# A change to a kernel

A Trainium2 kernel in Tile. Each change is traced through the code before it is run; then its result is given, and at the end why.

## The inputs

From the reference program:

~~~python
D_MODEL = 1024
BATCH = 1
SEQ = 512
DEPTH = 1
EPS = 1e-6
A_GROUPS = 8
A_GROUP_DIM = D_MODEL // A_GROUPS
A_WIDTH = A_GROUPS * A_GROUP_DIM
CHUNK = 128
B_HEADS = 8
B_HEAD_DIM = D_MODEL // 16
B_V_DIM = 2 * B_HEAD_DIM
QK_WIDTH = B_HEADS * 2 * B_HEAD_DIM
B_WIDTH = B_HEADS * B_V_DIM
Q_BLOCK = 128
IN_COLS = 2 * A_WIDTH + 2 * QK_WIDTH + B_WIDTH
N_GROUPS = 4
EXPERTS_PER_GROUP = 8
N_EXPERTS = N_GROUPS * EXPERTS_PER_GROUP
TOP_K = 2
D_EXPERT = D_MODEL // 4
MOE_BLOCK = 128
CHUNK_2 = 64
SB_BLOCK = 128
DN_HEADS = 4
DN_DK = 128
DN_DV = 128
DN_CONV = 4
SB_HEADS = 8
SB_DH = 64
DN_WIDTH = DN_HEADS * DN_DV
SB_WIDTH = SB_HEADS * SB_DH
N_BRANCH = 2
A_QKV1 = 2 * DN_HEADS * DN_DK + DN_WIDTH
A_Z1 = A_QKV1 + DN_WIDTH
A_B1 = A_Z1 + DN_HEADS
A_A1 = A_B1 + DN_HEADS
B_QKV1 = A_A1 + 3 * SB_WIDTH
B_Z1 = B_QKV1 + SB_WIDTH
G1 = B_Z1 + N_BRANCH * D_MODEL
PROJ_WIDTH = G1
_drawn_inputs = setup_inputs
def setup_inputs(seed=0):
    out = dict(first_inputs(seed))
    for name, value in second_inputs(seed + 1).items():
        if name != "x":
            out[name + "_2"] = value
    return out
def setup_inputs(seed=0):
    import zlib
    import numpy as np
    out = dict(_drawn_inputs(seed))
    spreads = {}
    factors = {'v_norm_g': 3.841,
     'b_s': 3.051,
     'q_norm_g': 4.395,
     'k_norm_g': 2.943,
     'lambda_k1': 5.281,
     'lambda_q2': 5.657,
     'sub_norm_g': 4.047,
     'b_gate': 3.865,
     'b_rg': 6.009,
     'b_re': 4.889,
     'norm_gain_2': 5.877,
     'b_gate_2': 8.0,
     'dn_out_gain_2': 8.0,
     'sb_q_gain_2': 8.0,
     'sb_k_gain_2': 8.0}
    for name, (base, spread) in spreads.items():
        noise = np.random.default_rng([zlib.crc32(name.encode()), seed]).standard_normal(out[name].shape)
        drawn = base * np.exp(spread * noise) if base else spread * noise
        out[name] = __import__('jax').numpy.asarray(drawn.astype(out[name].dtype))
    for name, factor in factors.items():
        out[name] = (out[name] * factor).astype(out[name].dtype)
    return out
~~~

## The kernel

This version passes the check below. Parts that the changes do not touch are left out, as marked.

~~~python
import math
from contextlib import ExitStack, contextmanager, nullcontext
import concourse.bass as bass
import concourse.tile as tile
from concourse import mybir
from concourse._compat import with_exitstack
from concourse.masks import make_identity
F = mybir.dt.float32
R = mybir.dt.float32r
I32 = mybir.dt.int32
BF = mybir.dt.bfloat16
AF = mybir.ActivationFunctionType
OP = mybir.AluOpType
AX = mybir.AxisListType
PSUM = bass.MemoryType.PSUM
P = 128
# ... lines 17 to 23 left out
    K.tc.cur_priority = value
    yield
    K.tc.cur_priority = old
def rsqrt_newton(K, out, src, scale, n, tag):
# ... lines 28 to 31 left out
    eng.tensor_scalar(v, src, scale, EPS, op0=OP.mult, op1=OP.add)
    ti = t.bitcast(I32)
    eng.tensor_scalar(ti, v.bitcast(I32), 1, None, op0=OP.logical_shift_right)
    eng.tensor_scalar(y.bitcast(I32), ti, -1.0, float(0x5F3759DF), op0=OP.mult, op1=OP.add)
    for it in range(3):
        eng.scalar_tensor_tensor(t, y, -0.5, y, op0=OP.mult, op1=OP.mult)
        eng.tensor_mul(t, t, v)
        last = eng.scalar_tensor_tensor(out if it == 2 else y, t, 1.5, y, op0=OP.add, op1=OP.mult)
    return last
def split_scaled(K, H, L, src, gain):
    K.nc.scalar.activation(H, src, AF.Copy, scale=gain)
    return K.nc.vector.scalar_tensor_tensor(L, src, gain, H.bitcast(F), op0=OP.mult, op1=OP.subtract)
def split_plain(K, H, L, src, eng=None):
    with K.tc.issue_after(K.h_after.ins) if K.h_after is not None else nullcontext():
        K.last_h = K.nc.scalar.copy(H, src)
    return (eng or K.nc.vector).tensor_sub(L, src, H.bitcast(F))
def load_w(K, W, n0, width, nk, name, hook=None):
    parts = []
    for q in range(0, nk, 4):
        raw = K.wp.tile([P, 4, width], F, name=f"raw_{name}_{q}", tag="raw", bufs=K.nraw)
        with K.tc.issue_after(K.load_after.ins) if K.load_after is not None else nullcontext():
            K.nc.sync.dma_start(raw, W[q * P:(q + 4) * P, n0:n0 + width].rearrange("(c p) n -> p c n", p=P))
        parts.append(raw)
        if q == 0 and hook is not None:
            hook()
    return parts
def dense(K, xs, W, n0, nk, evac, name, stationary="x", width=512, hook=None):
# ... lines 59 to 93 left out
def row_rms(K, src, out, name, both=False):
    nc = K.nc
    ss = K.sm.tile([P, 4, 2], F, name=f"ss_{name}", tag="ss")
    for t in range(4):
        for half in range(2):
            junk = K.sp.tile([P, 512], F, name=f"junk_{name}_{half}_{t}", tag=("junk", "jo")[half if both else 0],
                             bufs=(2, 1)[half if both else 0])
            if both and half:
                nc.vector.tensor_tensor_reduce(out=junk, in0=src[half][:, t], in1=src[half][:, t], op0=OP.mult, op1=OP.add,
# ... lines 103 to 108 left out
def const_cols(K, I, name, entries, dma):
    nc = K.nc
    rows = K.cp.tile([P, P], F, name=f"crows_{name}", tag="crows")
    cols = K.cp.tile([P, P], F, name=f"ccols_{name}")
# ... lines 113 to 118 left out
        K.c_off[key] = (cols, off)
# ... lines 120 to 123 left out
def consts_early(K, I):
    K.ident = K.cp.tile([P, P], F, name="ident")
    make_identity(K.nc, K.ident)
    K.c_off = {}
# ... lines 128 to 130 left out
    K.cc = colf
    const_cols(K, I, "a", [("g1", I["norm1_g"][0].rearrange("(c p) -> c p", p=P))], K.nc.scalar)
def consts(K, I):
# ... lines 134 to 136 left out
    const_cols(K, I, "b", [
        ("gq", I["q_norm_g"]), ("gk", I["k_norm_g"]), ("gsub", I["sub_norm_g"]), ("gv", I["v_norm_g"][0]),
        ("bg", seg("b_gate")), ("g2", seg("norm2_g")), ("g3", seg("norm_gain_2")), ("bg2", seg("b_gate_2")),
        ("gdn", I["dn_out_gain_2"]), ("cw", I["conv_w_2"][0].rearrange("k (c p) -> (k c) p", p=P)),
# ... lines 141 to 144 left out
def alibi(K):
# ... lines 146 to 148 left out
    base = K.cp.tile([P, 512], F, name="alibi")
# ... lines 150 to 153 left out
def neg_lambda(K, I):
    nc = K.nc
    lamv = K.sp.tile([P, 4, 64], F, name="lamv", tag="junk", bufs=2)
    for j, nm in enumerate(("lambda_q1", "lambda_k1", "lambda_q2", "lambda_k2")):
# ... lines 158 to 161 left out
    nc.vector.tensor_reduce(ls, lp, axis=AX.X, op=OP.add)
    nc.scalar.activation(ls, ls, AF.Exp)
    K.alog = K.cp.tile([P, 2, 4], F, name="alog")
    for j, nm in enumerate(("a_log_2", "dt_bias_2")):
        nc.sync.dma_start(K.alog[:, j], I[nm].to_broadcast((P, 4)))
    nc.scalar.activation(K.alog[:, 0], K.alog[:, 0], AF.Exp)
    nlam = K.sm.tile([P, 1], F, name="nlam")
    nc.vector.scalar_tensor_tensor(nlam, ls[:, 1:2], -0.2, ls[:, 0:1], op0=OP.add, op1=OP.subtract)
    return nlam
def first_attention(K, I, hs, filler):
# ... lines 172 to 174 left out
    def load_half(hh):
        tok = {}
        ssq = {}
        for nm, n0 in (("q", 2048), ("k", 3072)):
            T = K.t8.tile([P, 4, 512], F, name=f"{nm}tok{hh}", tag="t8")
            ss = K.sm.tile([P, 4, 8], F, name=f"ss{nm}{hh}")
            def ev(t, acc, T=T, ss=ss, nm=nm):
# ... lines 182 to 184 left out
                nc.vector.tensor_reduce(ss[:, t], junk.rearrange("p (g d) -> p g d", d=64), axis=AX.X, op=OP.add)
# ... lines 186 to 192 left out
            for t in range(4):
                v = T[:, t].rearrange("p (g d) -> p g d", d=64)
                nc.vector.tensor_mul(v, v, r[:, 8 * t:8 * t + 8].unsqueeze(2).to_broadcast((P, 8, 64)))
            tok[nm] = T
        V = K.t8.tile([P, 4, 512], F, name=f"vtok{hh}", tag="t8")
# ... lines 198 to 204 left out
    def scores(hh, j, Q, Kt):
# ... lines 206 to 208 left out
        for i, (src, g) in enumerate(((Q, "gq"), (Kt, "gk"))):
# ... lines 210 to 219 left out
        for b in range(4):
# ... lines 221 to 223 left out
            for i, (u, w) in enumerate(((0, 2), (0, 3), (1, 2))):
# ... lines 225 to 227 left out
            for c in range(2):
                nc.vector.tensor_tensor_reduce(
                    out=s[:, c, offs[b]:offs[b] + Ln], in0=pss[c][:, :Ln], in1=bias[:, 512 - Ln:],
                    op0=OP.add, op1=OP.max, scale=1.0, scalar=-3.0e38, accum_out=mx[:, b, c:c + 1])
        nc.vector.tensor_scalar_mul(mx, mx, -1.0)
        for b in range(4):
            for c in range(2):
                sl = s[:, c, offs[b]:offs[b] + P * (b + 1)]
                nc.scalar.activation(sl, sl, AF.Exp, bias=mx[:, b, c:c + 1], accum_out=sums[:, c, b:b + 1])
        rec = K.sm.tile([P, 2, 4], F, name=f"rec{h}", tag="rec", bufs=2)
        nc.vector.reciprocal(rec, sums)
# ... lines 239 to 241 left out
    def mix(st, V, O):
        h, cs, s, rec, coef, offs = st
        pso = K.psb.tile([P, 4, P], F, name=f"pso{h}", tag="ob", bufs=1)
        for b in range(4):
            sl = slice(offs[b], offs[b] + P * (b + 1))
            nc.vector.scalar_tensor_tensor(s[:, 0, sl], s[:, 1, sl], coef[:, b:b + 1], s[:, 0, sl],
                                           op0=OP.mult, op1=OP.add)
# ... lines 249 to 258 left out
        nc.vector.tensor_mul(O[:, :, cs], pso, rec[:, 0].unsqueeze(2).to_broadcast((P, 4, P)))
    def finish(hh, O):
        ss = K.sm.tile([P, 4, 4], F, name=f"sso{hh}")
        for t in range(4):
            junk = K.sp.tile([P, 512], F, name=f"jo{hh}{t}", tag="jo", bufs=1)
            nc.scalar.activation(junk, O[:, t], AF.Square)
            nc.vector.tensor_reduce(ss[:, t], junk.rearrange("p (g d) -> p g d", d=P), axis=AX.X, op=OP.add)
        r = K.sm.tile([P, 16], F, name=f"ro{hh}")
        rsqrt_newton(K, r, ss.rearrange("p a b -> p (a b)"), 1.0 / P, 16, f"o{hh}")
        for t in range(4):
            v = O[:, t].rearrange("p (g d) -> p g d", d=P)
            nc.vector.tensor_mul(v, v, r[:, 4 * t:4 * t + 4].unsqueeze(2).to_broadcast((P, 4, P)))
# ... lines 271 to 295 left out
        K.tc.cur_priority = p0 + 20000
        tok = nxt
    return halves, nxt
def gate_values(K, I, hs):
    nc = K.nc
    Vs = []
    for n in range(2):
        V = K.t8.tile([P, 4, 512], F, name=f"va{n}", tag="t8")
        ss = K.sm.tile([P, 4, 4], F, name=f"ssva{n}")
        def ev(t, acc):
# ... lines 306 to 308 left out
            nc.vector.tensor_reduce(ss[:, t], junk.rearrange("p (g d) -> p g d", d=P), axis=AX.X, op=OP.add)
# ... lines 310 to 317 left out
def gating(K, I, hs, Vs):
# ... lines 319 to 331 left out
    for n in range(2):
        z = K.sp.tile([P, 4, 512], F, name=f"z{n}", tag="s", bufs=2)
        for gg in range(4):
# ... lines 335 to 338 left out
            nc.vector.scalar_tensor_tensor(
                z[:, gg].rearrange("p (t s) -> p t s", s=P), ps, K.cc("gv", g),
                wb[:, 1, g:g + 1].to_broadcast((P, 4, P)), op0=OP.mult, op1=OP.add)
# ... lines 342 to 349 left out
def gate_unit(K, hs, Wg, g0, bkey, n, br, pool, tag):
    nc = K.nc
    g = pool.tile([P, 4, 512], F, name=f"g_{bkey}{br}{n}", tag=tag)
    def evg(t, acc):
        with after(K):
            nc.scalar.activation(g[:, t], acc, AF.Tanh, bias=K.cc(bkey, 8 * br + 4 * n + t), scale=0.5)
        nc.vector.tensor_scalar(g[:, t], g[:, t], 0.5, 0.5, op0=OP.mult, op1=OP.add)
# ... lines 357 to 378 left out
def first_block(K, I, dbg):
# ... lines 380 to 388 left out
    K.alibi = alibi(K)
# ... lines 390 to 393 left out
        h.append((K.t8.tile([P, 4, 512], R, name=f"hH{half}", tag="t8"),
                  K.t8.tile([P, 4, 512], R, name=f"hL{half}", tag="t8")))
# ... lines 396 to 402 left out
    for n in range(2):
        m = K.sp.tile([P, 4, 512], F, name=f"m1{n}", tag="s", bufs=2)
        for br, (ys, Wu) in enumerate(((ya, "w_up_a"), (yb, "w_up_b"))):
# ... lines 406 to 410 left out
def out_and_logits(K, I, m, xr):
    nc = K.nc
    wr = K.cp.tile([P, 8, 36], F, name="wr")
    K.br = K.cp.tile([P, 36], F, name="br")
    with K.tc.issue_after(K.sq_last.ins) if m is not None else nullcontext():
# ... lines 416 to 421 left out
    K.g2b = gg[:, 0]
    nc.scalar.dma_start(K.g2b, I["norm2_g"].to_broadcast((P, 1024)))
    G2 = K.t8r.tile([P, 2, 1024], F, name="G2", tag="t8r")
    K.Gs = [G2[:, 0], G2[:, 1], gg[:, 1]]
    for G in K.Gs:
        nc.gpsimd.memset(G, 0.0)
    K.h2d = K.dp.tile([512, 1024], F, name="x1d")
    K.ss2 = K.sm.tile([P, 4, 2], F, name="ss_n2")
    K.pre = {}
    def prefetch(e):
        K.pre[e] = moe_weights(K, I, e)
    x1, K.lgh = [], []
    for n in range(2):
# ... lines 435 to 467 left out
        for t in range(4):
            if n:
                with K.tc.issue_after(rdone.ins):
# ... lines 471 to 473 left out
        K.lgh = lgh
        for q in range(0, 4, 2):
            xg = K.sp.tile([P, 2, 512], F, name=f"x1g{n}{q}", tag="aT", bufs=2)
            nc.gpsimd.tensor_mul(xg, xo[:, q:q + 2], K.g2b[:, 512 * n:512 * n + 512].unsqueeze(1).to_broadcast((P, 2, 512)))
            nc.sync.dma_start(K.h2d.rearrange("(t p) d -> p t d", p=P)[:, q:q + 2, 512 * n:512 * n + 512], xg)
        x1.append(xo)
    return x1
def router_consts(K):
    nc, V = K.nc, K.nc.vector
# ... lines 483 to 486 left out
    K.slot = K.cp.tile([P, P], F, name="slot")
    V.tensor_copy(K.slot, it[:, 0])
    K.pj = K.cp.tile([P, 9], F, name="pj")
    V.tensor_copy(K.pj, it[:, 1, 0:9])
    pf = K.pj[:, 0:1]
    K.mh = K.cp.tile([P, 2], F, name="mh")
    V.tensor_scalar(K.mh[:, 0:1], pf, 64.0, None, op0=OP.is_lt)
    V.tensor_scalar(K.mh[:, 1:2], pf, 64.0, None, op0=OP.is_ge)
    K.Cb = K.cp.tile([P, 4, 16, 11], BF, name="Cb")
    V.tensor_copy(K.Cb[:, :, :, 0], pf.unsqueeze(2).to_broadcast((P, 4, 16)))
    for t in range(4):
        V.memset(K.Cb[:, t, :, 1], float(t - 32))
    K.ustr = K.cp.tile([P, 2, P], BF, name="ustr")
    V.tensor_sub(K.ustr[:, 0], K.uinc, K.ident)
    V.tensor_copy(K.ustr[:, 1], K.ones)
    K.JJ = K.cp.tile([P, 64], F, name="JJ")
    V.tensor_add(K.JJ, K.ident[:, 0:64], K.ident[:, 64:128])
def router(K):
# ... lines 505 to 508 left out
    def tmp(*shape):
        nonlocal off
        n = 1
        for v in shape:
            n *= v
        a = scr[:, off:off + n]
        off += n
        if len(shape) == 2:
            a = a.rearrange("p (a b) -> p a b", b=shape[1])
        elif len(shape) == 3:
            a = a.rearrange("p (a b c) -> p a b c", b=shape[1], c=shape[2])
        return a
    V = nc.vector
    def bc(a, shape):
        return a.to_broadcast((P,) + shape)
    lg = tmp(4, 36)
    V.tensor_mul(lg, K.lgh, bc(r2.unsqueeze(2), (4, 36)))
    V.tensor_add(lg, lg, bc(K.br.unsqueeze(1), (4, 36)))
    jf = K.pj[:, 1:9]
    def first_max(src, n, mx, oh, fi):
        g = src.shape[2]
        V.tensor_reduce(mx, src, axis=AX.X, op=OP.max)
        V.tensor_tensor(oh, src, bc(mx.unsqueeze(3), (4, g, n)), op=OP.is_equal)
        V.tensor_mul(oh, oh, bc(jf[:, :n].unsqueeze(1).unsqueeze(1), (4, g, n)))
        V.tensor_reduce(fi, oh, axis=AX.X, op=OP.min)
        V.tensor_tensor(oh, oh, bc(fi.unsqueeze(3), (4, g, n)), op=OP.is_equal)
    le = lg[:, :, 4:36].rearrange("p t (g e) -> p t g e", e=8)
    lgg = lg[:, :, 0:4].unsqueeze(2)
    m1, oh1, m2, oh2 = tmp(4, 4), tmp(4, 4, 8), tmp(4, 4), tmp(4, 4, 8)
    gm, ohg = tmp(4, 1), tmp(4, 1, 4)
    first_max(le, 8, m1, oh1, tmp(4, 4))
    le2 = tmp(4, 4, 8)
    V.scalar_tensor_tensor(le2, oh1, NEG, le, op0=OP.mult, op1=OP.add)
    first_max(lgg, 4, gm, ohg, tmp(4, 1))
    first_max(le2, 8, m2, oh2, tmp(4, 4))
    og = ohg.rearrange("p t o g -> p t (o g)")
    E1, E2 = oh1, oh2
    V.tensor_mul(E1, E1, bc(og.unsqueeze(3), (4, 4, 8)))
    V.tensor_mul(E2, E2, bc(og.unsqueeze(3), (4, 4, 8)))
    M = K.sm.tile([P, 5, 32], BF, name="Mcount")
    Mv = M[:, 0:4].rearrange("p t e -> p (t e)")
    E1f, E2f = (a.rearrange("p t g e -> p (t g e)") for a in (E1, E2))
    V.tensor_add(Mv, E1f, E2f)
    pre = K.sm.tile([P, 5, 32], BF, name="precount")
    V.memset(pre[:, 0], 0.0)
    for t in range(4):
        V.tensor_add(pre[:, t + 1], pre[:, t], M[:, t])
    psp = K.psb.tile([P, 5, 32], F, name="pspos", tag="b", bufs=3)
    nc.tensor.matmul(psp[:, 0:4], K.ustr[:, 0], M[:, 0:4], start=True, stop=False)
    nc.tensor.matmul(psp[:, 0:4], K.ustr[:, 1], pre[:, 0:4], start=False, stop=True)
    nc.tensor.matmul(psp[:, 4], K.ustr[:, 1], pre[:, 4], start=True, stop=True)
    K.posm = K.cp.tile([P, 4, 32], F, name="posm")
    big = tmp(4, 32)
    V.tensor_scalar(big.rearrange("p t e -> p (t e)"), Mv, -1.0e6, 1.0e6, op0=OP.mult, op1=OP.add)
    V.tensor_add(K.posm, big, psp[:, 0:4])
    def parts(src, out, n, eng):
        for i in range(3):
            eng.tensor_copy(out(i), src if n is None else bc(src.unsqueeze(2), (4, n)))
            if i < 2:
                eng.tensor_sub(src, src, out(i) if n is None else out(i)[:, :, 0])
    rp = tmp(4)
    nc.gpsimd.tensor_copy(rp, r2)
    parts(rp, lambda i: K.Cb[:, :, :, 2 + i], 16, nc.gpsimd)
    K.gi = K.cp.tile([P, 16], I32, name="gi")
    K.rs = K.cp.tile([P, 16], F, name="rslot")
    K.cs = K.cp.tile([P, 16], F, name="cslot")
    K.rd = K.cp.tile([P, 2, 16], F, name="rdup")
    def dispatch(k0, nk, c0, c1):
        nco = c1 - c0
        psd = K.psb.tile([P, nk, nco], F, name=f"psdisp{k0}_{c0}", tag="b", bufs=3)
        for k in range(k0, k0 + nk):
            D = one_hot(K, k)
            for t in range(4):
                nc.tensor.matmul(psd[:, k - k0], D[:, t].rearrange("p a b -> p (a b)"), K.Cb[:, t, k, c0:c1],
                                 start=(t == 0), stop=(t == 3))
        sb = K.sm.tile([P, nk, nco], F, name=f"sbd{k0}_{c0}")
        last = V.tensor_copy(sb, psd)
        ks = slice(k0, k0 + nk)
        if c0 == 0:
            last = slot_index(K, sb, K.gi[:, ks], K.rs[:, ks], nk, f"{k0}")
            dup_rows(K, K.rd[:, :, ks], K.rs[:, ks], f"{k0}")
        if c1 == 11:
            w = K.sm.tile([P, nk, 2], F, name=f"sw{k0}")
            V.tensor_reduce(w, sb[:, :, 5 - c0:11 - c0].rearrange("p k (j i) -> p k j i", i=3), axis=AX.X, op=OP.add)
            V.tensor_scalar(w[:, :, 0], w[:, :, 0], K.mh[:, 0:1], None, op0=OP.mult)
            V.scalar_tensor_tensor(K.cs[:, ks], w[:, :, 1], K.mh[:, 1:2], w[:, :, 0], op0=OP.mult, op1=OP.add)
        return last
    K.dispatch = dispatch
    done = dispatch(0, 2, 0, 5).ins
    mxc = tmp(1)
    with K.tc.issue_after(done):
# ... lines 600 to 631 stand in the diff
                              K.slot[:, 0:64].unsqueeze(1).unsqueeze(1).to_broadcast((P, 4, 2, 64)), op=OP.is_equal)
    return D
def slot_index(K, sb, gi, rs, nk, nm):
    V = K.nc.vector
    f = K.sm.tile([P, nk], F, name=f"sidx{nm}")
    V.scalar_tensor_tensor(f, sb[:, :, 1], 128.0, sb[:, :, 0], op0=OP.mult, op1=OP.add)
    V.tensor_scalar(f, f, 1.0, 4096.0, op0=OP.mult, op1=OP.add)
    last = V.tensor_copy(gi, f)
    V.tensor_add(rs, sb[:, :, 2], sb[:, :, 3])
    V.tensor_add(rs, rs, sb[:, :, 4])
    return last
def dup_rows(K, rd, rs, nm):
    nc = K.nc
    ps = K.psb.tile([P, 2, rs.shape[1]], F, name=f"psrd{nm}", tag="b", bufs=3)
    for j in range(2):
        for h in range(2):
            nc.tensor.matmul(ps[64 * h:64 * h + 64, j], K.ident[:, 64 * j:64 * j + 64], rs, start=True, stop=True,
                             tile_position=(0, 64 * h))
    nc.vector.tensor_copy(rd, ps)
def moe_weights(K, I, e, dyn=False):
    nc = K.nc
    if dyn:
        def src(w):
            return I[w][0][bass.ds(e, 1)].rearrange("o a b -> (o a) b")
        nm = "d"
    else:
        def src(w):
            return I[w][0][e]
        nm = str(e)
    w13 = []
    for q in range(2):
        t = K.t8.tile([P, 4, 512], F, name=f"w13_{nm}_{q}", tag="t8")
        for j, w in enumerate(("w1", "w3")):
            nc.sync.dma_start(t[:, :, 256 * j:256 * j + 256],
                              src(w)[512 * q:512 * q + 512, :].rearrange("(p c) n -> p c n", p=P))
        w13.append(t)
    if dyn or e % 3 == 2:
        w2 = K.wp.tile([P, 2, 1024], F, name=f"w2_{nm}", tag="raw", bufs=K.nraw)
    else:
        w2 = K.t8.tile([P, 2, 1024], F, name=f"w2_{nm}", tag="t8")
    nc.sync.dma_start(w2, src("w2").rearrange("(c p) n -> p c n", p=P))
    return w13, w2
def gather_rows(K, G, idx):
    K.nc.gpsimd.indirect_dma_start(out=G, out_offset=None, in_=K.h2d[:, :],
                                   in_offset=bass.IndirectOffsetOnAxis(ap=idx, axis=0),
                                   bounds_check=511, oob_is_err=False)
def pack_rows(K, G, nm):
    nc = K.nc
    S = K.sp.tile([P, 8, 2, 2, 64], R, name=f"S{nm}", tag="s", bufs=2)
    for q in range(2):
        ps = K.psb.tile([P, 4, 2, 64], F, name=f"psG{nm}{q}", tag="b", bufs=3)
        for d in range(4):
            nc.tensor.transpose(ps[:, d].rearrange("p a b -> p (a b)"), G[:, 512 * q + d:512 * q + 512:4], K.ident)
        H, L = S[:, 4 * q:4 * q + 4, :, 0], S[:, 4 * q:4 * q + 4, :, 1]
        nc.scalar.copy(H, ps)
        nc.vector.tensor_sub(L, ps, H.bitcast(F))
    return S
def expert_in(K, S, js, w13, rd, nm, mid=None):
    nc = K.nc
    acc = [K.psd.tile([P, 512], F, name=f"acc_e{nm}{j}", tag="acc") for j in js]
    for k in range(0, 8, 2):
        wH = K.wp.tile([P, 2, 512], R, name=f"ewH{nm}_{k}", tag="wH", bufs=K.nwh)
        wL = K.wp.tile([P, 2, 512], R, name=f"ewL{nm}_{k}", tag="wL", bufs=K.nwh)
        for kk in range(2):
            K.last_split = spl = split_plain(K, wH[:, kk], wL[:, kk], w13[k // 4][:, k % 4 + kk],
                                             nc.gpsimd if k + kk in K.pool_split else None)
        for kk in range(2):
            d = k + kk
            for a, j in zip(acc, js):
                st = S[:, d, j].rearrange("p a b -> p (a b)")
                nc.tensor.matmul(a, st, wH[:, kk], start=(d == 0), stop=False)
                mm = nc.tensor.matmul(a, st, wL[:, kk], start=False, stop=(d == 7))
        K.last_in = mm
        if mid is not None and k == 2:
            with K.tc.issue_after(spl.ins), K.tc.issue_after(mm.ins):
                mid()
    out = []
    for a, j in zip(acc, js):
        pre = K.sp.tile([P, 512], F, name=f"pre{nm}{j}", tag="bias", bufs=2)
        nc.scalar.activation(pre, a, AF.Copy, scale=rd[:, j:j + 1])
        pm = K.psb.tile([P, 4, 64], F, name=f"pm{nm}{j}", tag="b", bufs=3)
        for f in range(4):
            nc.tensor.matmul(pm[:, f], pre[:, f * P:f * P + P], K.JJ, start=True, stop=True)
        th = K.sp.tile([P, 2, 64], F, name=f"th{nm}{j}", tag="th", bufs=2)
        nc.scalar.activation(th, pm[:, 0:2], AF.Tanh, scale=0.5)
        hid = K.sp.tile([P, 2, 64], F, name=f"hid{nm}{j}", tag="hid", bufs=2)
        nc.vector.scalar_tensor_tensor(th, th, 1.0, pm[:, 0:2], op0=OP.add, op1=OP.mult)
        nc.vector.scalar_tensor_tensor(hid, th, 0.5, pm[:, 2:4], op0=OP.mult, op1=OP.mult)
        out.append(hid)
    return out
def expert_out(K, po, j, hid, w2):
    for n in range(2):
        for f in range(2):
            K.nc.tensor.matmul(po[n][64 * j:64 * j + 64], hid[:, f], w2[:, f, 512 * n:512 * n + 512],
                               start=(f == 0), stop=(f == 1), tile_position=(0, 64 * j))
def slot_map(K, D, nm):
    nc = K.nc
    ps = K.psb.tile([P, 512], BF, name=f"psD{nm}", tag="b", bufs=3)
    for t in range(4):
        nc.tensor.transpose(ps[:, t * P:t * P + P], D[:, t].rearrange("p a b -> p (a b)"), K.negm[:, 0])
    DT = K.sp.tile([P, 512], R, name=f"DT{nm}", tag="jo", bufs=1)
    nc.scalar.copy(DT, ps)
    return DT
def split_out(K, po, cs, nm):
    H, L = (K.sp.tile([P, 2, 512], R, name=f"Y{c}{nm}", tag="aT", bufs=2) for c in "HL")
    for n in range(2):
        split_scaled(K, H[:, n], L[:, n], po[n], cs)
    return H, L
def combine(K, H, L, DT, x, nm):
    nc = K.nc
    for t in range(4):
        for n in range(2):
            acc = K.psb.tile([P, 512], F, name=f"psc{nm}{t}{n}", tag=("b", "ob")[n], bufs=(3, 1)[n])
            nc.tensor.matmul(acc, DT[:, t * P:t * P + P], H[:, n], start=True, stop=False)
            nc.tensor.matmul(acc, DT[:, t * P:t * P + P], L[:, n], start=False, stop=True)
            nc.vector.tensor_add(x[n][:, t], x[n][:, t], acc)
def experts(K, S, w, rd, nm, mids):
    hid = []
    for j in range(2):
        hid += expert_in(K, S, [j], w[j][0], rd, f"{nm}{j}_", mids[j])
        if j == 0 and K.after_in is not None:
            K.after_in()
    po = [K.psd.tile([P, 512], F, name=f"po{nm}_{n}", tag="acc") for n in range(2)]
    for j in range(2):
        expert_out(K, po, j, hid[j], w[j][1])
    return po
# ... lines 758 to 770 stand in the diff
        if k + 3 < 16:
            gather_rows(K, K.Gs[k % 3], K.gi[:, k + 3:k + 4])
    pack(0)
# ... lines 774 to 786 stand in the diff
                DTs[k] = slot_map(K, one_hot(K, k), f"{k}")
        po = experts(K, Ss[k], w, K.rd[:, :, k], f"{k}", [lambda: mid(0), lambda: mid(1)])
        H, L = split_out(K, po, K.cs[:, k:k + 1], f"{k}")
        if k < 15:
            K.after_in = lambda H=H, L=L, k=k: combine(K, H, L, DTs[k], x1, f"{k}")
        else:
            combine(K, H, L, DTs[k], x1, f"{k}")
    return x1
def overflow(K, I, G, x1):
    nc, tc = K.nc, K.tc
    V = nc.vector
    pd = K.dp.tile([32, P, 4, 2], F, name="posd")
    rv = nc.values_load(K.mxi[0:1, 0:1], min_val=0, max_val=512)
    with tc.If(rv > 64):
        both = K.sp.tile([P, 32, 4, 2], F, name="posb", tag="ovf", bufs=1)
        V.tensor_copy(both[:, :, :, 0], K.posm.rearrange("p t e -> p e t"))
        V.tensor_copy(both[:, :, :, 1], K.ce.rearrange("p t e -> p e t"))
        nc.sync.dma_start(pd.rearrange("e p t i -> p e t i"), both)
        roff = K.cp.tile([P, 1], F, name="roff")
        V.memset(roff, -64.0)
        with tc.For_i(0, 4) as r:
            with tc.For_i(0, 32) as e:
                pe = K.sp.tile([P, 4, 2], F, name="pe", tag="ovp", bufs=1)
                nc.sync.dma_start(pe, pd[bass.ds(e, 1)].rearrange("o p t i -> (o p) t i"))
                V.tensor_scalar(pe[:, :, 0], pe[:, :, 0], roff, None, op0=OP.add)
                C = K.sp.tile([P, 4, 8], BF, name="ovC", tag="ovC", bufs=1)
                V.tensor_copy(C[:, :, 0:5], K.Cb[:, :, 0, 0:5])
                for i in range(3):
                    V.tensor_copy(C[:, :, 5 + i], pe[:, :, 1])
                    V.tensor_sub(pe[:, :, 1], pe[:, :, 1], C[:, :, 5 + i])
                D = K.sp.tile([P, 4, 2, 64], BF, name="ovD", tag="junk", bufs=2)
                V.tensor_tensor(D.rearrange("p t a b -> p t (a b)"), pe[:, :, 0:1].to_broadcast((P, 4, P)),
                                K.slot.unsqueeze(1).to_broadcast((P, 4, P)), op=OP.is_equal)
                ps = K.psb.tile([P, 1, 8], F, name="ovps", tag="b", bufs=3)
                for t in range(4):
                    nc.tensor.matmul(ps[:, 0], D[:, t].rearrange("p a b -> p (a b)"), C[:, t], start=(t == 0), stop=(t == 3))
                sb = K.sm.tile([P, 1, 8], F, name="ovsb")
                V.tensor_copy(sb, ps)
                gi = K.sm.tile([P, 1], I32, name="ovgi")
                rs = K.sm.tile([P, 1], F, name="ovrs")
                slot_index(K, sb, gi, rs, 1, "ov")
                rd = K.sm.tile([P, 2, 1], F, name="ovrd")
                dup_rows(K, rd, rs, "ov")
                cs = K.sm.tile([P, 1], F, name="ovcs")
                V.tensor_reduce(cs, sb[:, 0, 5:8], axis=AX.X, op=OP.add)
                gather_rows(K, G, gi)
                S = pack_rows(K, G, "ov")
                w13, w2 = moe_weights(K, I, e, dyn=True)
                hid = expert_in(K, S, [0, 1], w13, rd[:, :, 0], "ov")
                po = [K.psd.tile([P, 512], F, name=f"poov_{n}", tag="acc") for n in range(2)]
                for j in range(2):
                    expert_out(K, po, j, hid[j], w2)
                DT = slot_map(K, D, "ov")
                H, L = split_out(K, po, cs, "ov")
                combine(K, H, L, DT, x1, "ov")
            V.tensor_scalar(roff, roff, -128.0, None, op0=OP.add)
def consts2(K):
    nc = K.nc
    c = K.cp
    K.ones = c.tile([P, P], F, name="ones")
    nc.gpsimd.memset(K.ones, 1.0)
    K.uinc = c.tile([P, P], F, name="uinc")
    nc.gpsimd.affine_select(out=K.uinc, in_=K.ones, pattern=[[1, P]], base=0, channel_multiplier=-1,
                            compare_op=OP.is_ge, fill=0.0)
    up = K.sp.tile([P, P], F, name="upper", tag="junk", bufs=2)
    nc.vector.tensor_sub(up, K.uinc, K.ident)
    K.negm = c.tile([P, 2, P], BF, name="negm")
    nc.vector.tensor_copy(K.negm[:, 0], K.ident)
    nc.vector.tensor_scalar(K.negm[:, 1], up, -NEG, NEG, op0=OP.mult, op1=OP.add)
    xi = K.sp.tile([P, 2, P], I32, name="xi", tag="jo", bufs=1)
    nc.gpsimd.iota(xi[:, 0], [[1, P]], base=0, channel_multiplier=0)
    nc.gpsimd.iota(xi[:, 1], [[0, P]], base=0, channel_multiplier=1)
    nc.vector.tensor_tensor(xi[:, 0], xi[:, 0], xi[:, 1], op=OP.bitwise_xor)
    xf = K.sp.tile([P, P], F, name="xf", tag="bias", bufs=2)
    nc.vector.tensor_copy(xf, xi[:, 0])
    lm = [K.sp.tile([P, 4, P], F, name=f"lm{i}", tag="aT", bufs=2) for i in range(2)]
    lm = [lm[lb // 4][:, lb % 4] for lb in range(6)]
    for lb in range(6):
        nc.vector.scalar_tensor_tensor(lm[lb], xf, float(2 ** lb), up, op0=OP.is_ge, op1=OP.mult)
    for lb in range(5):
        nc.vector.tensor_sub(lm[lb], lm[lb], lm[lb + 1])
    K.mask0 = c.tile([P, 2, P], F, name="mask0")
    K.maskl = c.tile([P, 4, P // 2], F, name="maskl")
# ... lines 870 to 881 left out
    K.ntri = c.tile([P, 2, P], R, name="ntri")
    low = K.sp.tile([P, 2, P], F, name="low", tag="junk", bufs=2)
    nc.vector.tensor_scalar(low[:, 0], K.uinc, 1.0, -1.0, op0=OP.mult, op1=OP.add)
    nc.vector.tensor_scalar(low[:, 1], K.ones, -1.0, None, op0=OP.mult)
    nc.vector.tensor_copy(K.ntri, low)
def bcast3(a, n):
    return a.unsqueeze(2).to_broadcast((P, a.shape[1], n))
def delta_inputs(K, I, hs, W):
# ... lines 890 to 892 left out
    for ti, nm in enumerate(("k", "q", "v")):
# ... lines 894 to 896 left out
        T = K.t8.tile([P, 4, 512], F, name=f"tok2{nm}", tag="t8")
        def ev(h, acc, nm=nm, U=U, T=T, col0=col0, ti=ti):
# ... lines 899 to 901 left out
            nc.scalar.activation(y, acc, AF.Copy, scale=K.cc("cw", 36 + j0))
            nc.scalar.copy(U[:, h, 3:515], acc)
            for j in range(3):
                nc.vector.scalar_tensor_tensor(y, U[:, h, j:j + 512], K.cc("cw", 12 * j + j0), y, op0=OP.mult, op1=OP.add)
            nc.scalar.activation(th, y, AF.Tanh, scale=0.5)
            nc.vector.scalar_tensor_tensor(y, th, 1.0, y, op0=OP.add, op1=OP.mult)
# ... lines 908 to 913 left out
            else:
                nc.scalar.copy(dst, ps)
                nc.scalar.activation(th.rearrange("p (t d) -> p t d", d=P), ps, AF.Square)
                nc.vector.tensor_reduce(ss[:, ti, :, h], th.rearrange("p (t d) -> p t d", d=P), axis=AX.X, op=OP.add)
        K.pool_split = (0, 1) if nm == "k" else (1, 3)
# ... lines 919 to 925 left out
def delta_gates(K, I, BA):
# ... lines 927 to 930 left out
    nc.vector.tensor_scalar(beta, beta, 0.5, 0.5, op0=OP.mult, op1=OP.add)
# ... lines 932 to 935 left out
    nc.scalar.activation(l, l, AF.Exp, scale=-1.0)
    nc.scalar.activation(l, l, AF.Ln, bias=1.0)
    g = K.sm.tile([P, 4, 4], F, name="gdel")
    nc.vector.scalar_tensor_tensor(g, a, 0.0, l, op0=OP.max, op1=OP.add)
# ... lines 940 to 949 left out
    nc.scalar.activation(ex, ex, AF.Exp)
# ... lines 951 to 953 left out
def delta_prep(K, t, tok, r, dg, qT, kqT):
# ... lines 955 to 979 left out
    nc.scalar.activation(DL, DL, AF.Exp, scale=-1.0)
    nc.scalar.activation(DU, DU, AF.Exp)
# ... lines 982 to 992 left out
    MT, T, Tt, X = (W5[:, i] for i in range(4))
    for h in range(4):
        nc.scalar.activation(X[:, h], pk[:, h], AF.Copy, scale=beta[:, 4 * t + h:4 * t + h + 1])
    nc.vector.tensor_mul(X, X, DL)
    nc.vector.tensor_mul(kqT[:, t], pq, DU)
    pm = K.psb.tile([P, 4, P], F, name=f"psMT{t}", tag="b", bufs=3)
    for h in range(4):
        nc.tensor.transpose(pm[:, h], X[:, h], K.ident)
# ... lines 1001 to 1003 left out
    idb = K.ident.unsqueeze(1).to_broadcast((P, 4, P))
    nc.vector.tensor_mul(T, X, mb(1))
# ... lines 1006 to 1011 left out
def delta_level(K, sts, lb):
# ... lines 1013 to 1017 left out
    for st in sts:
        MT, T, Tt, X = (st["W5"][:, i] for i in (0, 1, 2, 3 + lb % 2))
        Te, Xe, Xo, To = half_blocks(T, lb, 0), half_blocks(X, lb, 0), half_blocks(X, lb, 1), half_blocks(Tt, lb, 1)
        vs.append((st, Te, To, Xe, X, Tt))
        nc.gpsimd.memset(Xo, 0.0)
        px = out(st, "X")
        for h in range(4):
            nc.tensor.matmul(px[:, h], MT[:, h], Te[:, h], start=True, stop=True)
        nc.vector.tensor_mul(Xe, px, K.maskl[:, lb - 1].rearrange("p (n b) -> p n b", b=2 ** lb).unsqueeze(1)
                             .to_broadcast((P, 4, 64 >> lb, 2 ** lb)))
    for st, Te, To, Xe, X, Tt in vs:
# ... lines 1029 to 1032 left out
    for st, Te, To, Xe, X, Tt in vs:
        p1 = out(st, "Tt", "ob", 1)
        for h in range(4):
            nc.tensor.matmul(p1[:, h], X[:, h], To[:, h], start=True, stop=True)
        nc.vector.tensor_sub(To, To, p1)
def delta_corner(K, sts, b):
# ... lines 1039 to 1041 left out
        return K.psb.tile([P, 4, b], F, name=f"ps{nm}{st['t']}c{b}", tag=tag, bufs=bufs)
# ... lines 1043 to 1046 left out
    for st in sts:
        MT, T, Tt, X = (st["W5"][:, i] for i in range(4))
        px = out(st, "X")
        for up, lo in pairs:
            mm(px, MT, T, up, lo, up)
        for i, (up, lo) in enumerate(pairs):
            (nc.vector.tensor_copy if i else nc.scalar.copy)(X[lo, :, up], px[lo])
    if b < 64:
        for st in sts:
            MT, T, Tt, X = (st["W5"][:, i] for i in range(4))
            p2 = out(st, "T")
            for up, lo in pairs:
                mm(p2, Tt, X, lo, lo, up)
            for up, lo in pairs:
                nc.vector.tensor_sub(T[lo, :, up], T[lo, :, up], p2[lo])
    for st in sts:
        MT, T, Tt, X = (st["W5"][:, i] for i in range(4))
        p1 = out(st, "Tt", "ob", 1)
        for up, lo in pairs:
            mm(p1, X, Tt, lo, up, lo)
# ... lines 1067 to 1081 left out
def delta_scan(K, tok, dg, qT, wT, kqT, O):
# ... lines 1083 to 1085 left out
    for t in range(4):
# ... lines 1087 to 1106 left out
        if t < 3:
# ... lines 1108 to 1111 left out
            if t:
                for h in range(4):
                    nc.vector.scalar_tensor_tensor(Sn[:, h], S[:, h], ex[:, 1, 4 * t + h:4 * t + h + 1], pS[:, h],
                                                   op0=OP.mult, op1=OP.add)
# ... lines 1116 to 1118 left out
def after(K):
    return K.tc.issue_after(K.act_mark.ins) if K.act_mark is not None else nullcontext()
OFFS = [0, 512, 896, 1152, 1280]
GROUPS = [(0, 1), (1, 2), (2, 4)]
def stick_qk(K, c2, Q, Kt):
    nc = K.nc
    qk = K.t8r.tile([P, 4, 512], R, name=f"qkbT{c2}", tag="t8r")
    for i, (src, gk) in enumerate(((Q, "gsq"), (Kt, "gsk"))):
        ps = K.psb.tile([P, 512], F, name=f"psqkb{c2}_{i}", tag="b", bufs=3)
        for t in range(4):
            nc.tensor.transpose(ps[:, t * P:t * P + P], src[:, t, c2 * P:c2 * P + P], K.ident)
        split_scaled(K, qk[:, 2 * i], qk[:, 2 * i + 1], ps, K.cc(gk))
    return qk
def stick_keep(K, h, qk):
# ... lines 1133 to 1137 left out
    for i, (k0, k1) in enumerate(GROUPS):
# ... lines 1139 to 1152 left out
        if h == 0 and k0 == 0:
            with K.tc.issue_after(ab.ins), K.tc.issue_after(K.tanh_last.ins):
                K.act_mark = nc.scalar.preload_act_table_set("natural_log_exp_and_others")
        with after(K):
            nc.scalar.activation(l, l, AF.Exp, scale=-1.0)
        K.ln_last = nc.scalar.activation(l, l, AF.Ln, bias=1.0)
        nc.vector.scalar_tensor_tensor(sp, z, 0.0, l, op0=OP.max, op1=OP.add)
# ... lines 1160 to 1162 left out
def stick_mix(K, h, st, po, V):
# ... lines 1164 to 1166 left out
    for k0, k1 in GROUPS:
# ... lines 1168 to 1180 left out
        nc.scalar.activation(LS[:, o], LS[:, o], AF.Exp)
# ... lines 1182 to 1199 left out
def second_block(K, I, x2, x2d):
# ... lines 1201 to 1204 left out
    K.h_after = K.sq_last
# ... lines 1206 to 1209 left out
        h.append((K.t8.tile([P, 4, 512], R, name=f"h3H{half}", tag="t8"),
                  K.t8.tile([P, 4, 512], R, name=f"h3L{half}", tag="t8")))
# ... lines 1212 to 1214 left out
    K.pool_split, K.load_after, K.h_after = (), None, None
# ... lines 1216 to 1218 left out
    def sq(i, t, src):
        junk = K.sp.tile([P, 512], F, name=f"jb{i}{t}", tag="junk", bufs=2)
        nc.scalar.activation(junk, src, AF.Square)
        nc.vector.tensor_reduce(ssb[:, i, t], junk.rearrange("p (g d) -> p g d", d=64), axis=AX.X, op=OP.add)
# ... lines 1223 to 1235 left out
    K.tc.cur_priority = p0 + 10000
# ... lines 1237 to 1241 left out
    V = K.t8.tile([P, 4, 512], F, name="vbtok", tag="t8")
# ... lines 1243 to 1245 left out
    for i, T in enumerate((Q, Kt)):
# ... lines 1247 to 1256 left out
        dense(K, hs, W, n0, 8, ev, nm, stationary="w")
        return Z
    def silu2_unit(n0, nm):
        z = K.t8.tile([P, 4, 512], F, name=nm, tag="t8")
        def evz(t, acc):
            th = K.sp.tile([P, 512], F, name=f"t{nm}{t}", tag="junk", bufs=2)
            K.tanh_last = nc.scalar.activation(th, acc, AF.Tanh, scale=0.5)
            nc.vector.scalar_tensor_tensor(z[:, t], th, 1.0, acc, op0=OP.add, op1=OP.mult)
        dense(K, hs, W, n0, 8, evz, nm, stationary="w")
        return z
    za = silu2_unit(1536, "za")
    with prio(K, p0):
# ... lines 1269 to 1279 left out
        for t in range(4):
            junk = K.sp.tile([P, 512], F, name=f"jo2{t}", tag="kT", bufs=2)
            nc.scalar.activation(junk, O[:, t], AF.Square)
            nc.vector.tensor_reduce(sso[:, 4 * t:4 * t + 4], junk.rearrange("p (g d) -> p g d", d=P), axis=AX.X, op=OP.add)
# ... lines 1284 to 1294 left out
    K.tc.cur_priority = p0 + 20000
    with prio(K, p0 + 30000):
        K.pool_split = (1, 3)
        gates = {(n, br): raw_unit(4104 + 1024 * br + 512 * n, f"gr{n}{br}") for n, br in ((0, 0), (0, 1), (1, 0))}
    K.pool_split = ()
    stick(K, Q, Kt, V, zb)
    K.tc.cur_priority = p0 + 40000
    K.act_mark = K.ln_last
    for (n, br), g in gates.items():
        for t in range(4):
            with after(K):
                nc.scalar.activation(g[:, t], g[:, t], AF.Tanh, bias=K.cc("bg2", 8 * br + 4 * n + t), scale=0.5)
            nc.vector.tensor_scalar(g[:, t], g[:, t], 0.5, 0.5, op0=OP.mult, op1=OP.add)
# ... lines 1308 to 1332 left out
def body(ctx: ExitStack, tc, I, O, dbg=None):
    K = Ctx()
    K.tc, K.nc = tc, tc.nc
    nc = tc.nc
    K.nraw, K.nwh = 2, 2
    K.act_mark = K.load_after = K.h_after = None
    K.pool_split = ()
    K.cp = ctx.enter_context(tc.tile_pool(name="cp", bufs=1))
    K.wp = ctx.enter_context(tc.tile_pool(name="wp", bufs=2))
    K.t8 = ctx.enter_context(tc.tile_pool(name="t8", bufs=12))
    K.t8r = ctx.enter_context(tc.tile_pool(name="t8r", bufs=2))
    K.psd = ctx.enter_context(tc.tile_pool(name="psd", bufs=4, space=PSUM))
    K.psb = ctx.enter_context(tc.tile_pool(name="psb", bufs=3, space=PSUM))
    K.dp = ctx.enter_context(tc.tile_pool(name="dp", bufs=1, space=bass.MemoryType.DRAM))
# ... lines 1347 to 1358 left out
    with ExitStack() as s1:
        K.sm = s1.enter_context(tc.tile_pool(name="sm", bufs=1))
        K.sp = s1.enter_context(tc.tile_pool(name="sp", bufs=2))
# ... lines 1362 to 1369 left out
        if dbg not in ("x1", "b2"):
            x = moe(K, I, x)
    if dbg in ("x1", "x2"):
        store(O, x)
        return
    K.sm = ctx.enter_context(tc.tile_pool(name="sm2", bufs=1))
    K.sp = ctx.enter_context(tc.tile_pool(name="sp2", bufs=2))
# ... lines 1377 to 1398 left out
~~~

## The check

Each version is built for the chip and then run in the instruction-level simulator with its race detector on. The run must end, and the outputs must be finite and agree with the reference within bounds. A version can fail by a data race, a semaphore race, a deadlock, NaN or inf, wrong values, a read of memory that it has not written, or a refusal by the build. The simulator fills memory that was never written with NaN and refuses most reads of bytes that still belong to an earlier tile. Tile gives a tile its slot at its first write; tiles of one tag take their slots in the order in which the code first writes them, while other ready work may be reordered; a deadlock over slots is found when the kernel is built.

## Change 1, to the kernel above

~~~diff
--- before.py
+++ after.py
@@ -600,32 +600,32 @@
         V.tensor_reduce(mxc, psp[:, 4], axis=AX.X, op=OP.max)
     K.mxi = K.cp.tile([P, 1], I32, name="mxi")
     V.tensor_copy(K.mxi, mxc)
-    eg = tmp(4, 4)
-    with K.tc.issue_after(done):
+    K.ce = K.cp.tile([P, 4, 32], F, name="ce")
+    def weights():
+        eg = tmp(4, 4)
         V.tensor_sub(eg, lg[:, :, 0:4], bc(gm, (4, 4)))
-    nc.scalar.activation(eg, eg, AF.Exp)
-    gate = tmp(4)
-    V.tensor_reduce(gate, eg, axis=AX.X, op=OP.add)
-    V.reciprocal(gate, gate)
-    d12, e2 = tmp(4, 4), tmp(4)
-    with K.tc.issue_after(done):
+        nc.scalar.activation(eg, eg, AF.Exp)
+        gate = tmp(4)
+        V.tensor_reduce(gate, eg, axis=AX.X, op=OP.add)
+        V.reciprocal(gate, gate)
+        d12, e2 = tmp(4, 4), tmp(4)
         V.tensor_sub(d12, m2, m1)
-    V.tensor_mul(d12, d12, og)
-    V.tensor_reduce(e2, d12, axis=AX.X, op=OP.add)
-    nc.scalar.activation(e2, e2, AF.Exp)
-    den = tmp(4)
-    V.tensor_scalar_add(den, e2, 1.0)
-    V.reciprocal(den, den)
-    cw = tmp(2, 4)
-    V.tensor_mul(cw[:, 0], gate, den)
-    V.tensor_mul(cw[:, 1], cw[:, 0], e2)
-    K.ce = K.cp.tile([P, 4, 32], F, name="ce")
-    c2 = tmp(4, 32)
-    for i, (o, E) in enumerate(((K.ce, E1), (c2, E2))):
-        V.tensor_mul(o, E.rearrange("p t g e -> p t (g e)"), bc(cw[:, i].unsqueeze(2), (4, 32)))
-    V.tensor_add(K.ce, K.ce, c2)
-    V.tensor_copy(c2, K.ce)
-    parts(c2.rearrange("p t (k j) -> p t k j", j=2), lambda i: K.Cb[:, :, :, 5 + i:11:3], None, V)
+        V.tensor_mul(d12, d12, og)
+        V.tensor_reduce(e2, d12, axis=AX.X, op=OP.add)
+        nc.scalar.activation(e2, e2, AF.Exp)
+        den = tmp(4)
+        V.tensor_scalar_add(den, e2, 1.0)
+        V.reciprocal(den, den)
+        cw = tmp(2, 4)
+        V.tensor_mul(cw[:, 0], gate, den)
+        V.tensor_mul(cw[:, 1], cw[:, 0], e2)
+        c2 = tmp(4, 32)
+        for i, (o, E) in enumerate(((K.ce, E1), (c2, E2))):
+            V.tensor_mul(o, E.rearrange("p t g e -> p t (g e)"), bc(cw[:, i].unsqueeze(2), (4, 32)))
+        V.tensor_add(K.ce, K.ce, c2)
+        V.tensor_copy(c2, K.ce)
+        parts(c2.rearrange("p t (k j) -> p t k j", j=2), lambda i: K.Cb[:, :, :, 5 + i:11:3], None, V)
+    K.weights = weights
 def one_hot(K, k):
     D = K.sp.tile([P, 4, 2, 64], BF, name=f"D{k}", tag="junk", bufs=2)
     K.nc.vector.tensor_tensor(D, K.posm[:, :, 2 * k:2 * k + 2].unsqueeze(3).to_broadcast((P, 4, 2, 64)),
@@ -758,13 +758,11 @@
 def moe(K, I, x1):
     nc, tc = K.nc, K.tc
     pre = K.pre
-    pre[2] = moe_weights(K, I, 2)
+    for e in range(2, 4):
+        pre[e] = moe_weights(K, I, e)
     router(K)
     for k in range(2):
         gather_rows(K, K.Gs[k], K.gi[:, k:k + 1])
-    overflow(K, I, K.Gs[2], x1)
-    K.dispatch(2, 4, 0, 11)
-    gather_rows(K, K.Gs[2], K.gi[:, 2:3])
     Ss, DTs = {}, {}
     def pack(k):
         Ss[k] = pack_rows(K, K.Gs[k % 3], str(k))
@@ -774,13 +772,22 @@
     K.pool_split = (1, 3, 5, 7)
     K.after_in = None
     for k in range(16):
+        if k == 13:
+            for e in (26, 27, 28):
+                pre[e] = moe_weights(K, I, e)
+            K.after_in()
+            K.after_in = None
+            overflow(K, I, K.Gs[1], x1)
         w = [pre[e] if e in pre else moe_weights(K, I, e) for e in (2 * k, 2 * k + 1)]
         def mid(j):
             if j == 0:
                 if k == 0:
+                    K.weights()
+                    K.dispatch(2, 4, 0, 11)
+                    gather_rows(K, K.Gs[2], K.gi[:, 2:3])
                     K.dispatch(0, 2, 5, 11)
-                if k < 2:
-                    K.dispatch(6 + 5 * k, 5, 0, 11)
+                elif k < 3:
+                    K.dispatch(1 + 5 * k, 5, 0, 11)
             else:
                 if k < 15:
                     pack(k + 1)
~~~

### Trace

**Step 1. Hunks in order.**
- Router tail: the gate arithmetic from `eg = tmp(4, 4)` to the last `parts(...)` moves into a closure `weights`, stored as `K.weights`. `K.ce` is allocated before it. The two `issue_after(done)` blocks go. Buffers touched: `scr` slices, `K.ce` (cp) and `K.Cb[:, :, :, 5:11]`.
- `moe` head: `pre[3]` is now prefetched too (tag `t8`). The call `overflow(K, I, K.Gs[2], x1)`, the call `K.dispatch(2, 4, 0, 11)` and the gather into `K.Gs[2]` are removed from there.
- Loop at k == 13: three early weight loads (26, 27, 28), an early `K.after_in()`, then `overflow` with `K.Gs[1]`.
- `mid(0)`: at k = 0 it runs `K.weights()`, `K.dispatch(2, 4, 0, 11)`, the gather of column 2 and `K.dispatch(0, 2, 5, 11)`. At k = 1 and 2 it runs `K.dispatch(1 + 5 * k, 5, 0, 11)`.

**Step 2. Closure names.** `weights` reads `lg`, `gm`, `m1`, `m2`, `og`, `E1`, `E2`, `parts` and `tmp`, all locals of `router`. `tmp` advances `off` through `nonlocal`, so the slices stay disjoint and the total taken is the same as before. `scr` is created in left-out lines, so its tag is unknown; its life now extends to `mid(0)` of k = 0. Nothing printed shows a conflict. The engines are unchanged: `V` ops and two `nc.scalar.activation` calls.

**Step 3. Who writes `K.Cb[..., 5:11]` before it is read?** `dispatch(0, 2, 0, 5)` in the router reads columns 0 to 4 only. Columns 2 to 4 come from `parts(rp, ...)` and columns 0 and 1 from `router_consts`. The first readers of columns 5 to 10 are `dispatch(2, 4, 0, 11)` and `dispatch(0, 2, 5, 11)`, both after `K.weights()` in `mid(0)`. This order holds.

**Step 4. Who writes `K.gi`, column by column, before each gather?** `slot_index(K, sb, K.gi[:, ks], ...)` runs only where `c0 == 0`.
- Router: `dispatch(0, 2, 0, 5)` writes columns 0 and 1.
- `mid(0)` at k = 0: `dispatch(2, 4, 0, 11)` writes columns 2 to 5.
- k = 1: `1 + 5 = 6`, columns 6 to 10.
- k = 2: `1 + 10 = 11`, columns 11 to 15.

The range is covered once each.

The readers: `for k in range(2)` gathers columns 0 and 1, both written. The printed body of `pack` then ends with `if k + 3 < 16: gather_rows(K, K.Gs[k % 3], K.gi[:, k + 3:k + 4])`, and the printed line `pack(0)` stands before the loop. With k = 0 this reads `K.gi[:, 3:4]`. Before the change, `K.dispatch(2, 4, 0, 11)` stood above it and had written column 3. After the change the only write of column 3 is in `mid(0)` of k = 0, which the code reaches later through `experts(...)`.

Could scheduling repair this? Tile takes its dependencies from access history in code order. The gather is recorded as a reader first and the later `tensor_copy(gi, f)` as a writer after it, so the write waits for the gather. The gather can only see the earlier contents of column 3.

What are those contents? `K.gi` is a `cp` tile, bufs 1, and nothing else printed writes it: no memset, and only columns 0 and 1 filled. So the 128 index words of column 3 are never-written memory.

**Step 5. What does the read cause?** The indirect DMA takes its row indices from unwritten bytes, the fault that the check names as a read of memory the version has not written. If the read were let through, a NaN pattern taken as int32 would lie beyond `bounds_check=511`, and with `oob_is_err=False` the rows would be skipped. `K.Gs[0]` would then keep expert pair 0's rows, because the transposes in `pack_rows` leave them there. At k = 2, `mid(1)` calls `pack(3)`, which packs `Gs[0]`, with `rd` and `cs` of pair 3 correctly computed. Pair 3 would then be evaluated on the wrong tokens, and the result would be finite but wrong. The unwritten read comes first in either case.

**Step 6. Other gathers.**
- Column 2 into `Gs[2]`: after its dispatch in `mid(0)`, and before `pack(2)` at k = 1.
- `pack(1)` in `mid(1)` of k = 0 gathers column 4, written in `mid(0)`.
- `pack(2)` at k = 1 gathers column 5, written.
- `pack(3)` at k = 2 gathers column 6, written at k = 1.
- `pack(8)` at k = 7 gathers column 11, written at k = 2.
- `pack(12)` at k = 11 gathers column 15; `pack(13)` gathers nothing.

Only column 3 is read early.

**Step 7. Overflow at k = 13.** Is `Gs[1]` free? 13 % 3 = 1, and `pack(13)` ran in `mid(1)` of k = 12 with no refill, so its contents are consumed. `Gs[2]` holds pair 14 and `Gs[0]` pair 15. Tag `s` has two slots: `Ss[13]` and the loop's `Sov`. The combine of k = 12 is flushed first by `K.after_in()`, so the single `jo` slot is free for `DTov`, provided `DTs[13]` is first written later. The printed `DTs[k] = slot_map(...)` uses the current k; its guard is left out. `K.after_in = None` is guarded in `experts`. `K.ce` and `K.posm` are written by then.

**Step 8. `t8` slots.** Pairs 26 to 28 take 2 + 3 + 3 = 8 (26 % 3 = 2 sends its `w2` to `raw`). The dynamic expert adds 2. With two residual tiles, if those live in `t8`, the total is 12 of 12. At the start, experts 0 to 3 take 3 + 3 + 2 + 3 = 11, and 13 with such residual tiles; the last load would then wait for expert 0's release. Expert 0's own loads and the gathers (gpsimd queue) do not stand behind it in printed code, so no cycle is visible.

**Step 9. Weighing.** The premature read of `K.gi[:, 3:4]` by `pack(0)` is certain on every schedule, since code order fixes the dependency, and it is met before the loop over experts begins. The remaining concerns (slots at k = 13) are possible at most and come later. The forecast is a failure by reading memory never written. The alternative label, should the simulator let integer indices through and skip the rows, is wrong values in pair 3.

Verdict before the run: it reads memory that it has not written, or goes out of bounds (chance of passing: 4 in 100).

### Result

The version read memory that it had not written, or went out of bounds.

~~~text
RuntimeError: Attempt to read data for sbuf tensor gi_4395 (id: 495) accessed memory that's uninitialized
~~~

## Trying a fix

Step 4 found it: `gi_4395` is `K.gi`, whose column 3 `pack(0)` reads before `dispatch(2, 4, 0, 11)` writes it. The refill of `K.Gs[0]` must follow that dispatch. Moving only this gather beside column 2's keeps the dispatch deferred.

~~~diff
--- before.py
+++ after.py
@@ -767,5 +767,5 @@
     def pack(k):
         Ss[k] = pack_rows(K, K.Gs[k % 3], str(k))
-        if k + 3 < 16:
+        if 0 < k < 13:
             gather_rows(K, K.Gs[k % 3], K.gi[:, k + 3:k + 4])
     pack(0)
@@ -786,4 +786,5 @@
                     K.dispatch(2, 4, 0, 11)
                     gather_rows(K, K.Gs[2], K.gi[:, 2:3])
+                    gather_rows(K, K.Gs[0], K.gi[:, 3:4])
                     K.dispatch(0, 2, 5, 11)
                 elif k < 3:
~~~

Columns 2 and 3 now follow their dispatch, and later refills read columns 4 to 15 after theirs. `pack(0)` has read `K.Gs[0]` before its refill, and `pack(3)` comes at k = 2. No tile is added, and the failing version was built, so a slot deadlock is unlikely. The risks left are faults that the early stop hid: `overflow` at k = 13, where step 8 counts up to 12 of 12 `t8` slots. A pass is likely. Chance of passing: 86 in 100.

The patched version passed the check.

The run confirms that the patch cures the fault in build and simulator; it was not run on a chip. The deferred dispatch, the deferred weights and `overflow` at k = 13 all stay. Nothing printed shows whether the run entered `with tc.If(rv > 64):`, so the pass need not have exercised the body of the moved `overflow`. Given up is only the early issue of one gather: column 3's now waits for its dispatch in `mid(0)`, with `pack(3)` at k = 2 as its consumer. The printed gathers show no other place to mend. The two hunks were tested only together.

## Why change 1 failed

The rule, from the code and the message: the bytes of a tile that a gather takes as its indices must be written earlier in code order than the gather that reads them. Tile orders the later write behind the earlier read, so no schedule helps. Before the change, the dispatch stood above `pack(0)`.

By the code a chip would be harmed too (not run): the column would hold leftover words, so rows would be skipped or wrong ones fetched, and pair 3 would run on wrong tokens.

The trace in hindsight. Step 4 decided it, by listing the writers column by column. Step 8 says "Pairs 26 to 28"; these are experts, of pairs 13 and 14, since pairs run 0 to 15. Its slot count stands: 2 + 3 + 3 = 8. Step 9 says that the concern over slots at k = 13 would "come later", and the try lists the 12 of 12 slots among faults that the early stop hid; but a deadlock over slots is found when the kernel is built, before any read is simulated, and the failing version had been built. Step 7 says of `DTs[k]` that "its guard is left out", but the line follows the diff's last printed line directly, at the indentation of `if k < 15:`, so it has no further guard. Steps 2 and 8 leaned on left-out lines (the tag of `scr`, the pool of the residual tiles). The patched version keeps those lines, so its pass settles these doubts for build and simulator. Step 5's skipped rows and pair 3 on wrong tokens are not run.

To carry over. When a producer that fills a tile by column ranges is moved into a later callback, list for each column the writer and the first reader in code order, including readers hidden in a prefetch with an index offset such as `k + 3`.
